# Splitting the output-projection weights into DRAM during the value-projection phase, earlier loading of the gate operands, and the buffers that feed the first output projection

A Trainium2 kernel in Tile, reviewed for correctness before it was run.

## The reference

~~~python
import jax, jax.numpy as jnp
from jax import lax
import numpy as np
D_MODEL = 1024
BATCH = 1
SEQ = 2048
DEPTH = 1
SB_HEAD_DIM = 64
SB_WIDTH = D_MODEL // 2
SB_HEADS = SB_WIDTH // SB_HEAD_DIM
GLA_HEADS = 4
GLA_WIDTH = D_MODEL - SB_WIDTH
GLA_DV = GLA_WIDTH // GLA_HEADS
GLA_DK = GLA_DV // 2
GLA_KEY_WIDTH = GLA_HEADS * GLA_DK
GLA_GATE_RANK = 16
GLA_GATE_NORMALIZER = 16.0
GLA_CHUNK = 64
Q_BLOCK = 128
D_FF = 2816
CONV_WIDTH = 3
EPS = 1e-6
IN_SPLITS = (SB_WIDTH, SB_WIDTH, SB_WIDTH,
             GLA_KEY_WIDTH, GLA_KEY_WIDTH, GLA_WIDTH,
             GLA_GATE_RANK, GLA_WIDTH)
IN_COLS = sum(IN_SPLITS)
kernel_name = "hybrid_stickbreak_gla_convffn"
def rms_norm(x, g):
    xf = x.astype(jnp.float32)
    y = xf * lax.rsqrt(jnp.mean(xf * xf, axis=-1, keepdims=True) + EPS)
    return (y * g.astype(jnp.float32)).astype(x.dtype)
def head_rms_norm(o, g):
    B, H, S, d = o.shape
    of = o.astype(jnp.float32)
    of = of * lax.rsqrt(jnp.mean(of * of, axis=-1, keepdims=True) + EPS)
    of = jnp.transpose(of, (0, 2, 1, 3)).reshape(B, S, H * d)
    return (of * g.astype(jnp.float32)).astype(o.dtype)
def to_heads(t, n_heads):
    B, S, W = t.shape
    return jnp.transpose(t.reshape(B, S, n_heads, W // n_heads), (0, 2, 1, 3))
def stick_breaking_attention(q, k, v):
    B, H, S, d = q.shape
    scale = d ** -0.5
    outs = []
    for i in range(S // Q_BLOCK):
        q0 = i * Q_BLOCK
        kn = q0 + Q_BLOCK
        z = jnp.einsum('bhqd,bhkd->bhqk', q[:, :, q0:kn], k[:, :, :kn]).astype(jnp.float32) * scale
        t_idx = q0 + jnp.arange(Q_BLOCK)[:, None]
        s_idx = jnp.arange(kn)[None, :]
        strict = s_idx < t_idx
        log1m = jnp.where(strict, -jax.nn.softplus(z), 0.0)
        after = lax.cumsum(log1m, axis=3, reverse=True) - log1m
        w = jnp.where(strict, jnp.exp(jax.nn.log_sigmoid(z) + after), 0.0)
        outs.append(jnp.einsum('bhqk,bhkd->bhqd', w.astype(v.dtype), v[:, :, :kn]))
    return jnp.concatenate(outs, axis=2)
def gla_chunked(q, k, v, log_a):
    B, H, S, dk = q.shape
    dv = v.shape[-1]
    C = GLA_CHUNK
    N = S // C
    f32 = jnp.float32
    qf = q.astype(f32).reshape(B, H, N, C, dk) * (dk ** -0.5)
    kf = k.astype(f32).reshape(B, H, N, C, dk)
    vf = v.astype(f32).reshape(B, H, N, C, dv)
    b = jnp.cumsum(log_a.astype(f32).reshape(B, H, N, C, dk), axis=3)
    b_last = b[:, :, :, -1:, :]
    q_dec = qf * jnp.exp(b)
    k_inv = kf * jnp.exp(-b)
    k_end = kf * jnp.exp(b_last - b)
    causal = jnp.tril(jnp.ones((C, C), dtype=f32))
    attn = jnp.einsum('bhnik,bhnjk->bhnij', q_dec, k_inv) * causal
    o_intra = jnp.einsum('bhnij,bhnjv->bhniv', attn, vf)
    chunk_kv = jnp.einsum('bhnck,bhncv->bhnkv', k_end, vf)
    decay = jnp.exp(b_last[:, :, :, 0, :])
    def step(state, inp):
        kv_n, dec_n = inp
        return dec_n[..., None] * state + kv_n, state
    init = jnp.zeros((B, H, dk, dv), dtype=f32)
    _, prev = lax.scan(step, init, (jnp.moveaxis(chunk_kv, 2, 0), jnp.moveaxis(decay, 2, 0)))
    prev = jnp.moveaxis(prev, 0, 2)
    o_inter = jnp.einsum('bhnck,bhnkv->bhncv', q_dec, prev)
    return (o_intra + o_inter).reshape(B, H, S, dv).astype(v.dtype)
def causal_depthwise_conv(u, w, bias):
    S = u.shape[1]
    up = jnp.pad(u, ((0, 0), (CONV_WIDTH - 1, 0), (0, 0)))
    out = bias
    for tap in range(CONV_WIDTH):
        out = out + w[tap] * up[:, tap:tap + S]
    return out
def setup_inputs(seed: int = 0) -> dict:
    key = jax.random.key(seed)
    ks = jax.random.split(key, 16)
    nrm = lambda k, shape, s: jax.random.normal(k, shape, dtype=jnp.float32) * s
    gain = lambda k, shape: 1.0 + 0.02 * jax.random.normal(k, shape, dtype=jnp.float32)
    return {
        "x": nrm(ks[0], (BATCH, SEQ, D_MODEL), 1.0),
        "attn_norm_g": gain(ks[1], (DEPTH, D_MODEL)),
        "w_in": nrm(ks[2], (DEPTH, D_MODEL, IN_COLS), D_MODEL ** -0.5),
        "w_gate_up": nrm(ks[3], (DEPTH, GLA_GATE_RANK, GLA_KEY_WIDTH), GLA_GATE_RANK ** -0.5),
        "b_gate_up": nrm(ks[4], (DEPTH, GLA_KEY_WIDTH), 0.1),
        "sb_out_g": gain(ks[5], (DEPTH, SB_WIDTH)),
        "gla_out_g": gain(ks[6], (DEPTH, GLA_WIDTH)),
        "w_out": nrm(ks[7], (DEPTH, D_MODEL, D_MODEL), D_MODEL ** -0.5),
        "ffn_norm_g": gain(ks[8], (DEPTH, D_MODEL)),
        "w_ffn_up": nrm(ks[9], (DEPTH, D_MODEL, 2 * D_FF), D_MODEL ** -0.5),
        "conv_w": nrm(ks[10], (DEPTH, CONV_WIDTH, 2 * D_FF), CONV_WIDTH ** -0.5),
        "conv_b": nrm(ks[11], (DEPTH, 2 * D_FF), 0.01),
        "w_ffn_down": nrm(ks[12], (DEPTH, D_FF, D_MODEL), D_FF ** -0.5),
        "final_norm_g": gain(ks[13], (D_MODEL,)),
    }
def reference(x, attn_norm_g, w_in, w_gate_up, b_gate_up, sb_out_g, gla_out_g, w_out,
              ffn_norm_g, w_ffn_up, conv_w, conv_b, w_ffn_down, final_norm_g):
    offsets = list(np.cumsum(IN_SPLITS)[:-1])
    for l in range(DEPTH):
        h = rms_norm(x, attn_norm_g[l])
        proj = h @ w_in[l]
        sb_q, sb_k, sb_v, g_q, g_k, g_v, g_lr, g_og = jnp.split(proj, offsets, axis=-1)
        o_sb = stick_breaking_attention(to_heads(sb_q, SB_HEADS), to_heads(sb_k, SB_HEADS),
                                        to_heads(sb_v, SB_HEADS))
        o_sb = head_rms_norm(o_sb, sb_out_g[l])
        log_a = jax.nn.log_sigmoid((g_lr @ w_gate_up[l] + b_gate_up[l]).astype(jnp.float32)) / GLA_GATE_NORMALIZER
        o_gla = gla_chunked(to_heads(g_q, GLA_HEADS), to_heads(g_k, GLA_HEADS),
                            to_heads(g_v, GLA_HEADS), to_heads(log_a, GLA_HEADS))
        o_gla = head_rms_norm(o_gla, gla_out_g[l]) * jax.nn.silu(g_og)
        x = x + jnp.concatenate([o_sb, o_gla], axis=-1) @ w_out[l]
        h = rms_norm(x, ffn_norm_g[l])
        u = causal_depthwise_conv(h @ w_ffn_up[l], conv_w[l], conv_b[l])
        a, val = jnp.split(u, 2, axis=-1)
        x = x + (jax.nn.silu(a) * val) @ w_ffn_down[l]
    return rms_norm(x, final_norm_g)
_drawn_inputs = setup_inputs
def setup_inputs(seed=0):
    import zlib
    import numpy as np
    out = dict(_drawn_inputs(seed))
    spreads = {}
    factors = {'b_gate_up': 3.629,
     'sb_out_g': 4.625,
     'gla_out_g': 7.774,
     'ffn_norm_g': 4.874,
     'conv_b': 8.0,
     'final_norm_g': 2.743}
    for name, (base, spread) in spreads.items():
        noise = np.random.default_rng([zlib.crc32(name.encode()), seed]).standard_normal(out[name].shape)
        drawn = base * np.exp(spread * noise) if base else spread * noise
        out[name] = __import__('jax').numpy.asarray(drawn.astype(out[name].dtype))
    for name, factor in factors.items():
        out[name] = (out[name] * factor).astype(out[name].dtype)
    return out
~~~

## The kernel before

This version passed the check below.

Parts that the change does not touch are left out, as marked.

~~~python
from contextlib import ExitStack
import concourse.bass as bass
import concourse.tile as tile
from concourse import mybir
from concourse.masks import make_identity
from concourse._compat import with_exitstack
F32 = mybir.dt.float32
F32R = mybir.dt.float32r
AF = mybir.ActivationFunctionType
ALU = mybir.AluOpType
AX = mybir.AxisListType
PSUM = bass.MemoryType.PSUM
DRAM = bass.MemoryType.DRAM
P = 128
D = 1024
KT = D // P
S = 2048
TB = 512
NB = S // TB
HD = 64
SBH = 8
NPAIR = 2
C = 64
DFF = 2816
NCH = DFF // P
EPS = 1e-6
NEG = -1e30
OFF_Q, OFF_K, OFF_V, OFF_GQK, OFF_GV, OFF_LR, OFF_OG = 0, 512, 1024, 1536, 2048, 2560, 2576
GROUPS = (8, 7, 7)
LAG = 5
SPAN = 1030.0
FILL = 4.0
FIRST = 4 * SBH + LAG + 4
LEAD = 4
PAIRS = (8 + LAG + 5, 16 + LAG + 5, 24 + LAG + 5)
GATED = {4: (2, 0), 5: (2, 1), 6: (3, 0), 7: (3, 1)}
LATE = {5: 3}
@with_exitstack
def hybrid_block_kernel(ctx, tc, x, attn_norm_g, w_in, w_gate_up, b_gate_up, sb_out_g,
# ... lines 40 to 47 left out
    const = ctx.enter_context(tc.tile_pool(name="const", bufs=1))
    dram = ctx.enter_context(tc.tile_pool(name="dram", bufs=1, space=DRAM))
    ident = const.tile([P, P], F32, name="ident")
    make_identity(nc, ident)
    nhalf = const.tile([P, 4], F32, name="nhalf")
    nc.vector.memset(nhalf, -0.5)
    one = const.tile([P, 1], F32, name="one")
    nc.vector.memset(one, 1.0)
    bgate = const.tile([P, NPAIR], F32, name="bgate")
    g_o = const.tile([P, KT], F32, name="g_o")
    dec = [const.tile([P, S // C], F32, name=f"dec{j}") for j in range(NPAIR)]
    qs = [[dram.tile([P, 2, TB], F32R, name=f"qs{h}_{b}") for b in range(NB)] for h in range(SBH)]
    kvs = [dram.tile([P, SBH, 2, TB], F32R, name=f"kvs{b}") for b in range(NB)]
    gs = [[dram.tile([3, P, TB], F32, name=f"gs{j}_{b}") for b in range(NB)] for j in range(NPAIR)]
    gvs = [dram.tile([TB, 512], F32, name=f"gvs{b}") for b in range(NB)]
    gon = [dram.tile([TB, 512], F32, name=f"gon{b}") for b in range(NB)]
    osc = [dram.tile([TB, D], F32, name=f"osc{b}") for b in range(NB)]
    wup = [[dram.tile([P, 2, KT, P], F32R, name=f"wup{s}_{c}") for c in range(NCH)] for s in range(2)]
    wdn = [[dram.tile([P, 2, 512], F32R, name=f"wdn{n}_{c}") for c in range(NCH)] for n in range(2)]
    wou = [[dram.tile([P, 2, 512], F32R, name=f"wou{n}_{c}") for c in range(KT)] for n in range(2)]
    def rstd_of(pool, ss, n, width, tag):
        ms = pool.tile([P, width], F32, tag=tag + "m", name=tag + "m")
        nc.gpsimd.tensor_scalar(out=ms, in0=ss, scalar1=1.0 / n, scalar2=EPS, op0=ALU.mult, op1=ALU.add)
        r = pool.tile([P, width], F32, tag=tag + "r", name=tag + "r")
        nc.gpsimd.tensor_tensor(out=r, in0=ms, in1=nhalf[:, :width], op=ALU.pow)
        return r
    def split_psum(hi, lo, ps, scale=None):
        if scale is None:
            nc.scalar.activation(hi, ps, AF.Copy)
            nc.vector.tensor_tensor(out=lo, in0=ps, in1=hi.bitcast(F32), op=ALU.subtract)
        else:
            nc.scalar.activation(hi, ps, AF.Identity, scale=scale)
            nc.vector.scalar_tensor_tensor(out=lo, in0=ps, scalar=scale, in1=hi.bitcast(F32),
                                           op0=ALU.mult, op1=ALU.subtract)
    def split_w(hi, lo, raw, eng=nc.gpsimd):
        nc.scalar.activation(hi, raw, AF.Copy)
        eng.tensor_tensor(out=lo, in0=raw, in1=hi.bitcast(F32), op=ALU.subtract)
    low = ctx.enter_context(tc.tile_pool(name="low", bufs=1))
    big = ctx.enter_context(tc.tile_pool(name="big", bufs=1))
    pc = ctx.enter_context(tc.tile_pool(name="pc", bufs=4, space=PSUM))
    def slot(n, shape, dtype, name):
        return big.tile(shape, dtype, tag=f"slot{n}", name=name)
    cp1 = ExitStack()
    c1 = ExitStack()
    if True:
        c1.enter_context(tc.tile_pool(name="rpad", bufs=1, side="right")).tile([P, 24], F32, name="rpad")
        def w_tile(shape, dtype, name):
            return low.tile(shape, dtype, tag="w", name=name, bufs=4)
        def raw_tile(shape, dtype, name):
            return low.tile(shape, dtype, tag="raw", name=name, bufs=2)
        def m1_tile(shape, dtype, name):
            return low.tile(shape, dtype, tag="m1", name=name)
        def n_tile(shape, name):
            return low.tile(shape, F32, tag="n", name=name)
        def n2_tile(shape, name):
            return low.tile(shape, F32, tag="n2", name=name)
        ev = c1.enter_context(tc.tile_pool(name="ev", bufs=2, side="right"))
        pt = cp1.enter_context(tc.tile_pool(name="pt", bufs=4, space=PSUM))
        hh, hl = ([[None] * 2 for _ in range(NB)] for _ in range(2))
        for n in (6, 7, 8, 9, 10, 11, 14, 15, 0, 1, 2, 3, 4, 5, 12, 13):
            b, u = n // 4, n % 2
            if n % 4 < 2:
                hh[b][u] = slot(n, [P, 4, TB], F32R, f"hh{b}_{u}")
            else:
                hl[b][u] = slot(n, [P, 4, TB], F32R, f"hl{b}_{u}")
        wv = w_in.rearrange("(k p) c -> p k c", p=P)
        def load_chunk(off):
            his, los = [], []
            for k2 in range(KT // 2):
                raw = raw_tile([P, 2, 512], F32, "raw")
                nc.sync.dma_start(out=raw, in_=wv[:, 2 * k2:2 * k2 + 2, off:off + 512])
                pair = w_tile([P, 2, 2, 512], F32R, "w")
                hi, lo = pair[:, 0], pair[:, 1]
                split_w(hi, lo, raw, nc.vector if k2 % 2 else nc.gpsimd)
                his += [hi[:, 0, :], hi[:, 1, :]]
                los += [lo[:, 0, :], lo[:, 1, :]]
            return his, los
        def mm_ps():
            return pc.tile([P, 512], F32, tag="c", name="mm")
        def mm_feat(w, b, f):
            ps = mm_ps()
            whi, wlo = w
            fs = slice(f * P, (f + 1) * P)
            for k in range(KT):
                nc.tensor.matmul(ps, whi[k][:, fs], hh[b][k // 4][:, k % 4, :], start=(k == 0), stop=False)
                nc.tensor.matmul(ps, whi[k][:, fs], hl[b][k // 4][:, k % 4, :], start=False, stop=False)
                nc.tensor.matmul(ps, wlo[k][:, fs], hh[b][k // 4][:, k % 4, :], start=False, stop=(k == KT - 1))
            return ps
        def mm_tok(w, b, t):
            ps = mm_ps()
            whi, wlo = w
            ts = slice(t * P, (t + 1) * P)
            for k in range(KT):
                nc.tensor.matmul(ps, hh[b][k // 4][:, k % 4, ts], whi[k], start=(k == 0), stop=False)
                nc.tensor.matmul(ps, hh[b][k // 4][:, k % 4, ts], wlo[k], start=False, stop=False)
                nc.tensor.matmul(ps, hl[b][k // 4][:, k % 4, ts], whi[k], start=False, stop=(k == KT - 1))
            return ps
        def gv_block(w, b):
            for t in range(4):
                ps = mm_tok(w, b, t)
                gt = ev.tile([P, 2, TB], F32, tag="ev", name="gt")[:, 0]
                nc.scalar.activation(gt, ps, AF.Copy)
                nc.sync.dma_start(out=gvs[b][t * P:(t + 1) * P, :], in_=gt)
        with tc.tile_pool(name="xp", bufs=2, side="right") as xp, tc.tile_pool(name="sm", bufs=2, side="right") as sm:
            gat = m1_tile([P, D], F32, "gat")
            def prep(b):
                for t in range(4):
                    xt = xp.tile([P, D], F32, tag="xt", name="xt")
                    r0 = b * TB + t * P
                    nc.sync.dma_start(out=xt, in_=x[r0:r0 + P, :])
                    if r0 == 0:
                        nc.scalar.dma_start(out=gat, in_=attn_norm_g.to_broadcast([P, D]))
                    xn = xp.tile([P, D], F32, tag="xn", name="xn")
                    ss = sm.tile([P, 1], F32, tag="ss", name="ss")
                    nc.scalar.activation(xn, xt, AF.Square, accum_out=ss)
                    r = rstd_of(sm, ss, D, 1, "n")
                    nc.vector.scalar_tensor_tensor(out=xn, in0=xt, scalar=r, in1=gat, op0=ALU.mult, op1=ALU.mult)
                    for k4 in range(2):
                        tp = pt.tile([P, 4, P], F32, tag="tp", name="tp")
# ... lines 167 to 171 left out
                        split_psum(dh, dl, tp)
            prep(0)
            w = load_chunk(OFF_GV)
            for b in range(NB):
                if b + 1 < NB:
                    prep(b + 1)
                gv_block(w, b)
        nc.sync.dma_start(out=bgate, in_=b_gate_up.rearrange("o (j p) -> p (o j)", p=P))
        nc.sync.dma_start(out=g_o[:, 0:4], in_=sb_out_g.rearrange("o (j p) -> p (o j)", p=P))
        nc.sync.dma_start(out=g_o[:, 4:8], in_=gla_out_g.rearrange("o (j p) -> p (o j)", p=P))
        with tc.tile_pool(name="lr", bufs=2, side="right") as lp, tc.tile_pool(name="lc", bufs=1, side="right") as lc:
            lraw = lc.tile([P, KT, 16], F32, name="lraw")
            nc.sync.dma_start(out=lraw, in_=wv[:, :, OFF_LR:OFF_LR + 16])
            lw = lc.tile([P, KT, 2, 16], F32R, name="lw")
            split_w(lw[:, :, 0, :], lw[:, :, 1, :], lraw)
            gur = lc.tile([96, 256], F32, name="gur")
            for u in range(6):
                nc.sync.dma_start(out=gur[16 * u:16 * (u + 1), :], in_=w_gate_up)
            gu = lc.tile([96, 256], F32R, name="gu")
            nc.scalar.activation(gu, gur, AF.Copy)
            nc.vector.tensor_tensor(out=gu[64:96, :], in0=gur[64:96, :], in1=gu[64:96, :].bitcast(F32),
                                    op=ALU.subtract)
            mask = lc.tile([P, TB], F32, name="mask")
            nc.vector.memset(mask, 1.0)
            nc.vector.memset(mask.rearrange("p (n c) -> p n c", c=P)[:, :, 0:1], 0.0)
            w = load_chunk(OFF_GQK)
            for b in range(NB):
                pl = mm_ps()
                for k in range(KT):
                    lk = lw[:, k].rearrange("p l r -> p (l r)")
                    nc.tensor.matmul(pl[0:32, :], lk, hh[b][k // 4][:, k % 4, :], start=(k == 0), stop=False)
                    nc.tensor.matmul(pl[0:32, :], lk, hl[b][k // 4][:, k % 4, :], start=False, stop=(k == KT - 1))
                lr = lp.tile([96, TB], F32R, tag="lr", name="lr", bufs=1)
                nc.scalar.activation(lr[0:32, :], pl[0:32, :], AF.Copy)
                nc.scalar.activation(lr[64:96, :], pl[0:32, :], AF.Copy)
                nc.vector.tensor_tensor(out=lr[32:64, :], in0=pl[0:32, :], in1=lr[0:32, :].bitcast(F32),
                                        op=ALU.subtract)
                pq0 = mm_feat(w, b, 0)
                for j in range(NPAIR):
                    pg = mm_ps()
                    nc.tensor.matmul(pg, gu[:, j * P:(j + 1) * P], lr, start=True, stop=True)
                    bj = bgate[:, j:j + 1]
                    e0 = lp.tile([P, TB], F32, tag="e0", name="e0")
                    nc.scalar.activation(e0, pg, AF.Abs, bias=bj)
                    nc.scalar.activation(e0, e0, AF.Exp, scale=-1.0)
                    nc.scalar.activation(e0, e0, AF.Ln, bias=one)
                    la = lp.tile([P, TB], F32, tag="la", name="la")
                    nc.vector.tensor_scalar(out=la, in0=pg, scalar1=bj, scalar2=0.0, op0=ALU.add, op1=ALU.min)
                    nc.vector.tensor_tensor(out=la, in0=la, in1=e0, op=ALU.subtract)
                    bc = lp.tile([P, TB], F32, tag="bc", name="bc")
                    nc.vector.tensor_tensor_scan(out=bc, data0=mask, data1=la, initial=0.0,
                                                 op0=ALU.mult, op1=ALU.add)
                    bcn = bc.rearrange("p (n c) -> p n c", c=P)
                    bl, bm = la, e0
                    nc.vector.tensor_tensor(out=bl.rearrange("p (n c) -> p n c", c=P),
                                            in0=bcn[:, :, P - 1:P].to_broadcast([P, 4, P]), in1=bcn,
                                            op=ALU.subtract)
                    nc.vector.tensor_tensor(out=bm.rearrange("p (n c) -> p n c", c=P), in0=bcn,
                                            in1=bcn[:, :, C - 1:C].to_broadcast([P, 4, P]), op=ALU.subtract)
                    eb = lp.tile([P, TB], F32, tag="eb", name="eb")
                    nc.scalar.activation(eb, bm, AF.Exp, scale=1.0 / 16)
# ... lines 233 to 238 left out
                    nc.scalar.activation(dj[:, :, 0], bcn[:, :, C - 1], AF.Exp, scale=1.0 / 16)
                    nc.gpsimd.tensor_copy(out=dj[:, :, 1], in_=eb.rearrange("p (n c) -> p n c", c=P)[:, :, P - 1])
                    pq = pq0 if j == 0 else mm_feat(w, b, j)
                    nc.vector.scalar_tensor_tensor(out=eb, in0=pq, scalar=float(HD ** -0.5), in1=eb,
                                                   op0=ALU.mult, op1=ALU.mult)
                    nc.sync.dma_start(out=gs[j][b][0], in_=eb)
                    pk = mm_feat(w, b, 2 + j)
                    nc.vector.tensor_tensor(out=en, in0=pk, in1=en, op=ALU.mult)
                    nc.sync.dma_start(out=gs[j][b][1], in_=en)
                    nc.vector.tensor_tensor(out=ee, in0=pk, in1=ee, op=ALU.mult)
                    nc.sync.dma_start(out=gs[j][b][2], in_=ee)
        cg = ExitStack()
        gl = cg.enter_context(tc.tile_pool(name="gl", bufs=2, side="right"))
        gst = cg.enter_context(tc.tile_pool(name="gst", bufs=1, side="right"))
        gvr = m1_tile([P, 2, 512], F32, "gv")
        gmask = n_tile([P, 2, P], "gmask")
        nc.vector.memset(gmask, 1.0)
        nc.gpsimd.affine_select(out=gmask, in_=gmask, pattern=[[0, 2], [1, P]], compare_op=ALU.is_ge,
                                fill=0.0, base=0, channel_multiplier=-1)
        sts = [[gst.tile([P, P], F32, name=f"S{j}_{i}") for i in range(3)] for j in range(NPAIR)]
        qbd = [gst.tile([P, 2, P], F32, name=f"qbd{i}") for i in range(3)]
        kTs = [[gst.tile([P, P], F32R, name=f"kT{i}{l}") for l in range(2)] for i in range(2)]
        am2 = n2_tile([P, 2, 2, P], "am")
        ams = [am2[:, i] for i in range(2)]
        for zt in [*qbd, am2, *(sts[j][0] for j in range(NPAIR))]:
            nc.vector.memset(zt.bitcast(F32), 0.0)
        def three(out, a, b, start, stop):
            (ah, al), (bh, bl) = a, b
            nc.tensor.matmul(out, ah, bh, start=start, stop=False)
            nc.tensor.matmul(out, ah, bl, start=False, stop=False)
            nc.tensor.matmul(out, al, bh, start=False, stop=stop)
        def gla():
            cnt = 0
            scur = [0, 0]
            for i in range(NB):
                for t in range(4):
                    gv = gvr[:, t % 2, :]
                    nc.sync.dma_start(out=gv, in_=gvs[i][t * P:(t + 1) * P])
                    gvh = gl.tile([P, 512], F32R, tag="gvh", name="gvh", bufs=2)
                    gvl = gl.tile([P, 512], F32R, tag="gvl", name="gvl", bufs=1)
                    split_w(gvh, gvl, gv)
                    ts = slice(t * P, (t + 1) * P)
                    og = gl.tile([P, 4, P], F32, tag="og", name="og", bufs=1)
                    for j in range(NPAIR):
                        g3 = gl.tile([P, 2, P], F32, tag="g3", name="g3")
# ... lines 284 to 291 left out
                        psa = pt.tile([P, 512], F32, tag="tp", name="psa")
                        kis = [gl.tile([P, P], F32R, tag=f"ki{l}", name="kis", bufs=1) for l in range(2)]
                        split_w(*kis, ki, nc.vector)
                        qbs = [gl.tile([P, 2, P], F32R, tag=f"qb{l}", name="qbs", bufs=1) for l in range(2)]
# ... lines 296 to 304 left out
                        pkv = pt.tile([P, 256], F32, tag="tp", name="pkv")
# ... lines 306 to 317 left out
                        po = pt.tile([P, 512], F32, tag="tp", name="po")
# ... lines 319 to 323 left out
                        ss = gl.tile([P, 2], F32, tag="gss", name="gss")
                        if cnt == 1:
                            gl.tile([P, 16], F32, tag="pad", name="glpad", bufs=1)
                        jk = gl.tile([P, P], F32, tag="jk", name="jk", bufs=1)
# ... lines 328 to 335 left out
        def qk_group(w, b, f, is_q):
            ps = mm_feat(w, b, f)
            up, dn = slice(0, HD), slice(HD, P)
            if is_q:
                for a, src in enumerate((up, dn)):
                    t2 = ev.tile([P, 2, TB], F32R, tag="ev", name="q2")
# ... lines 342 to 347 left out
            else:
                t2 = ev.tile([P, 2, TB], F32R, tag="ev", name="k2")
# ... lines 350 to 353 left out
        def v_group(w, b, t):
            ps = mm_tok(w, b, t)
            vt = ev.tile([P, SBH, 2, HD], F32R, tag="ev", name="vt")
# ... lines 357 to 378 left out
        def og_group(b, t):
# ... lines 380 to 389 left out
            ge = ev.tile([P, 2, TB], F32, tag="ev", name="ge")
# ... lines 391 to 396 left out
    bc_ = ctx.enter_context(tc.tile_pool(name="bc", bufs=1))
    at = ctx.enter_context(tc.tile_pool(name="at", bufs=2))
    pz = ctx.enter_context(tc.tile_pool(name="pz", bufs=2, space=PSUM))
    pt = ctx.enter_context(tc.tile_pool(name="ptb", bufs=1, space=PSUM))
    pa = ctx.enter_context(tc.tile_pool(name="pa", bufs=1, space=PSUM))
    class Ring:
        def __init__(self, items):
            self.items, self.n = list(items), 0
        def next(self):
            self.n += 1
            return self.items[(self.n - 1) % len(self.items)]
    identr = bc_.tile([P, P], F32R, name="identr")
    mbias = bc_.tile([P, P], F32R, name="mbias")
    mring = Ring([bc_.tile([P, TB + 1], F32, name=f"mt{i}") for i in range(2)])
    bc_.tile([P, 16], F32, name="bcpad")
# ... lines 412 to 439 left out
    def attention_steps(blocks, rings, behind=1, banks=None):
# ... lines 441 to 444 left out
        def make_weights(u, t):
# ... lines 446 to 460 left out
            z = pz.tile([P, TB], F32, tag="z", name="z")
# ... lines 462 to 479 left out
            if c > 0:
                cy = at.tile([P, 1], F32, tag=f"cy{t}", name="cy")
# ... lines 482 to 485 left out
        def transpose_weights(u, kb):
# ... lines 487 to 491 left out
            tp = pool.tile([P, 4, P], F32, tag=tag, name="tp")
# ... lines 493 to 498 left out
        def weigh(u, kb, wh, wl, cs):
# ... lines 500 to 502 left out
            if hd["acc"] is None:
                hd["acc"] = pa.tile([P, TB], F32, tag="acc", name="acc")
# ... lines 505 to 513 left out
        def finish(u, asb):
            i, h, c = units[u]
            tp = pz.tile([P, 4, P], F32, tag="z", name="tpf")
# ... lines 517 to 523 left out
            if u == 0:
                at.tile([P, 16], F32, tag="pad", name="atpad", bufs=1)
            ss = at.tile([P, 4], F32, tag="ss", name="ss")
# ... lines 527 to 532 left out
        N = 4 * len(units)
# ... lines 534 to 550 left out
    cc = ctx.enter_context(tc.tile_pool(name="cc", bufs=1))
    cwb = cc.tile([P, 4, 2 * NCH], F32, name="cwb")
    cw, cb = cwb[:, 0:3, :], cwb[:, 3, :]
    crow = c1.enter_context(tc.tile_pool(name="crow", bufs=1, side="right")).tile([2 * NCH, 4, P], F32, name="crow")
    nc.sync.dma_start(out=crow[:, 0:3, :], in_=conv_w.rearrange("k (n p) -> n k p", p=P))
    nc.sync.dma_start(out=crow[:, 3, :], in_=conv_b.rearrange("o (n p) -> (o n) p", p=P))
    qk1 = c1.enter_context(tc.tile_pool(name="q1", bufs=1, side="right")).tile([P, 2, 2, TB], F32R, name="qk1")
    q1, kv1 = qk1[:, 0], qk1[:, 1]
    early, shared = early_memory(q1, kv1)
    def o_feat(b, f, psum, tag, ot=None):
# ... lines 561 to 566 left out
        tp = psum.tile([P, 4, P], F32, tag=tag, name="tpo")
# ... lines 568 to 572 left out
    def gated_rows(n):
        hi, lo = (slot(6 + 2 * n + u, [P, 4, TB], F32R, f"g{n}_{u}") for u in range(2))
        return [(hi[:, k, :], lo[:, k, :]) for k in range(4)]
    first = attention_steps([0], early, behind=2, banks=(pc, "c"))
    gring = Ring([])
    oT = {}
    steps = 0
    for b in range(NB):
        for t in range(4):
            if (b, t) == (1, 0):
                tpc = pc.tile([P, 4, 2 * NCH], F32, tag="c", name="tpc")
# ... lines 584 to 586 left out
            for part, _ in enumerate(og_group(b, t)):
                if b > 0:
                    if steps < (16 * (b - 1) + 4 * t + part + 1) * FIRST // 46:
                        next(first, None)
                        steps += 1
                    for f, when in enumerate(PAIRS):
                        if f not in oT and steps >= when:
                            oT[f] = o_feat(0, f, pc, "c")
                for f, row in GATED.items():
                    if f not in oT and (b, t) >= row:
                        oT[f] = o_feat(0, f, pc, "c", ot=ots[f % 4])
            if (b, t) == (1, 3):
                gring.items += gated_rows(0)
                a4 = slot(4, [P, 4, TB], F32, "wtC")
                w45 = slot(5, [P, 2, 2, TB], F32R, "ws45")
                wsr.items += [w45[:, 0], w45[:, 1]]
                ots = [a4[:, k, :].rearrange("p (t q) -> p t q", t=4) for k in range(4)]
            elif (b, t) == (2, 3):
                gring.items += gated_rows(1)
                wraw = slot(11, [P, 4, TB], F32, "wraw")
                wsplit = slot(10, [P, 4, TB], F32R, "wsplit")
    for _ in first:
        pass
    wmore = slot(14, [P, 4, TB], F32R, "wmore")
    ahead = [Ring([wraw[:, k, :] for k in range(4)]),
             Ring([m[:, 2 * u:2 * u + 2, :] for m in (wsplit, wmore) for u in range(2)])]
    del wsr.items[2:]
    c1.close()
    rings, o2 = later_memory(*shared[:-1], a4, shared[-1])
    otring = Ring([o2[:, n, :].bitcast(F32).rearrange("p (t q) -> p t q", t=4) for n in range(2)])
    wu = ctx.enter_context(tc.tile_pool(name="wu", bufs=2))
    wd = ctx.enter_context(tc.tile_pool(name="wd", bufs=3))
    cp = ctx.enter_context(tc.tile_pool(name="cp", bufs=2))
    sm = ctx.enter_context(tc.tile_pool(name="sm3", bufs=4))
    g_f = cc.tile([P, KT], F32, name="g_f")
    nc.sync.dma_start(out=g_f, in_=ffn_norm_g.rearrange("o (j p) -> p (o j)", p=P))
    halo = [cc.tile([P, 2 * NCH, 2], F32, name=f"halo{i}") for i in range(2)]
    hadd = cc.tile([P, 2 * NCH, 2], F32, name="hadd")
    x1 = [slot(12 + u, [P, 2, D], F32, f"x1_{u}") for u in range(2)]
    h2h, h2l = [], []
    ur = Ring([w_tile([P, 2, KT, P], F32R, f"u{n}") for n in range(3)])
    d01 = w_tile([P, 2, 2, 512], F32R, "d01")
    dr = Ring([d01[:, 0], d01[:, 1], m1_tile([P, 2, 512], F32R, "d2")])
    drt = wd.tile([P, 2, 512], F32, tag="draw", name="draw", bufs=1)
    drr = Ring([drt[:, 0, :], drt[:, 1, :]])
    gfin = []
    wuv = w_ffn_up.rearrange("(k p) (s c) -> p s k c", p=P, s=2)
# ... lines 634 to 636 left out
    def after_attention():
        if done < total:
            return False
        if not spare:
            spare.extend(slot(n, [P, 4, TB], F32R, f"dw{n}") for n in range(3))
            dr.items += [m[:, 2 * u:2 * u + 2, :] for m in spare for u in range(2)]
        return True
    def accumulate(lhs, w_rows, kept, b, squares=None, extra=None, stagger=False, rstds=None, rows=None, first=None,
                   final=False):
        G = len(lhs)
        if rows is None:
            rows = range(G)
        for n in range(2):
            alone = False if n == 0 and first else after_attention()
            ns = slice(n * 512, (n + 1) * 512)
            banks = ((pa, "acc"), (pt, "tp"), (pz, "z"), (pz, "z")) if alone else ((pc, "c"),) * 4
            accs = [pool.tile([P, 512], F32, tag=tag, name=f"d{t}") for t, (pool, tag) in enumerate(banks)]
            def load(ci):
                at_ = kept[n][rows[ci]]
                pair = first[1].next() if n == 0 and first else dr.next()
                if b > 0:
                    nc.sync.dma_start(out=pair.bitcast(F32), in_=at_.bitcast(F32))
                else:
                    raw = first[0].next() if n == 0 and first else drr.next()
                    nc.sync.dma_start(out=raw, in_=w_rows[rows[ci] * P:(rows[ci] + 1) * P, ns])
                    split_w(pair[:, 0, :], pair[:, 1, :], raw, nc.vector if first and n == 0 and ci % 2 else nc.gpsimd)
                    nc.gpsimd.dma_start(out=at_.bitcast(F32), in_=pair.bitcast(F32))
                whi, wlo = pair[:, 0, :], pair[:, 1, :]
                return whi, wlo
            def mm(ci, ts_, w):
                gh, gw = lhs[ci]
                whi, wlo = w
                for t in ts_:
                    ts = slice(t * P, (t + 1) * P)
                    nc.tensor.matmul(accs[t], gh[:, ts], whi, start=(ci == 0), stop=False)
                    nc.tensor.matmul(accs[t], gh[:, ts], wlo, start=False, stop=False)
                    nc.tensor.matmul(accs[t], gw[:, ts], whi, start=False, stop=(ci == G - 1))
            w0, w1 = load(0), load(1)
            mm(0, (0, 1, 2), w0)
            yield 1.9
            mm(1, (0, 1, 2), w1)
            yield 1.9
            mm(0, (3,), w0)
            mm(1, (3,), w1)
            if extra is not None and n == 1:
                extra(n, 1, G)
            yield 1.3
            R = 3 if n == 1 and stagger else 0
            for ci in range(2, G - R):
                mm(ci, range(4), load(ci))
                if extra is not None:
                    extra(n, ci, G)
                yield 2.6
            tail = [(ci, load(ci)) for ci in range(G - R, G)]
            for t in range(4):
                for ci, w in tail:
                    mm(ci, (t,), w)
                if extra is not None and 0 < t <= R:
                    extra(n, G - R + t - 1, G)
                xs = x1t(t)[:, ns]
                nc.vector.tensor_tensor(out=xs, in0=accs[t], in1=xs, op=ALU.add)
                if squares is not None:
                    jk = cp.tile([P, TB], F32, tag="sg", name="jk", bufs=1)
# ... lines 700 to 703 left out
                    else:
                        r = rstds[0][:, t:t + 1]
                        nc.vector.tensor_tensor(out=r, in0=squares[:, t, 1:2], in1=squares[:, t, 0:1], op=ALU.add)
                        if final:
                            root(r)
                        else:
                            nc.gpsimd.tensor_tensor(out=r, in0=r, in1=nhalf[:, 0:1], op=ALU.pow)
                if R:
                    yield 0.65 * R
    def root(r):
        y = sm.tile([P, 2], F32, tag="rt", name="rt", bufs=4)
# ... lines 715 to 719 left out
    def ffn(b, oT, rows, nextT):
        def load_x(u):
            r0 = b * TB + u * 2 * P
            nc.sync.dma_start(out=x1[u], in_=x[r0:r0 + 2 * P, :].rearrange("(t p) d -> p t d", p=P))
        def previous(n, ci, G):
            if n == 0 and 2 <= ci < 6:
                results[-1](ci - 2)
                if ci % 2:
                    load_x(ci // 2 - 1)
        def remaining(n, ci, G):
            if n == 0 and ci in LATE:
                f = LATE[ci]
                oT[order.index(f)] = o_feat(0, f, pz, "z")
        if b == 0:
            load_x(0)
            load_x(1)
        sq1 = sm.tile([P, 4, 2], F32, tag="sq1", name="sq1", bufs=2)
        r1 = sm.tile([P, 4], F32, tag="r1", name="r1", bufs=1)
        r2 = sm.tile([P, 4], F32, tag="r2", name="r2", bufs=2)
        rs1, rs2 = ([r[:, t:t + 1] for t in range(4)] for r in (r1, r2))
        last = b + 1 == NB
        yield from accumulate(oT, w_out, wou, b, squares=sq1, stagger=True, rstds=[r1], rows=rows,
                              extra=previous if b > 0 else remaining, first=None if b > 0 else ahead)
        if b == 0:
            h2h.extend(slot(10 + u, [P, 4, TB], F32R, f"h2h{u}") for u in range(2))
            h2l.extend(slot(14 + u, [P, 4, TB], F32R, f"h2l{u}") for u in range(2))
        yield FILL
        dgs = []
        for t in range(4):
            dg = cc.tile([P, P], F32, tag=f"dg{t}", name="dg")
            nc.vector.tensor_scalar(out=dg, in0=ident, scalar1=rs1[t], scalar2=None, op0=ALU.mult)
            dgs.append(dg)
        for k in range(KT):
            tp = pc.tile([P, 4, P], F32, tag="c", name="tpu")
            for t in range(4):
                nc.tensor.matmul(tp[:, t, :], x1t(t)[:, k * P:(k + 1) * P], dgs[t], start=True, stop=True)
            split_psum(h2h[k // 4][:, k % 4, :], h2l[k // 4][:, k % 4, :], tp.rearrange("p t q -> p (t q)"),
                       scale=g_f[:, k:k + 1])
            yield 0.9
        hcur, hprev = halo[b % 2], halo[(b + 1) % 2]
        if b > 0:
# ... lines 761 to 763 left out
            nc.vector.tensor_tensor(out=hadd[:, :, 1], in0=hprev[:, :, 1], in1=cw[:, 0, :], op=ALU.mult)
        ch0 = 0
        sq2 = sm.tile([P, 4, 2], F32, tag="sq2", name="sq2", bufs=2)
        for gi, G in enumerate(GROUPS):
            gts = []
            for c in range(ch0, ch0 + G):
                cs = []
                for s in range(2):
                    pair = ur.next()
                    whi, wlo = pair[:, 0], pair[:, 1]
                    if b > 0:
                        nc.sync.dma_start(out=pair.bitcast(F32), in_=wup[s][c].bitcast(F32))
                    else:
                        raw = wu.tile([P, KT, P], F32, tag="uraw", name="uraw")
# ... lines 778 to 780 left out
                    ps = pc.tile([P, TB], F32, tag="c", name="ups")
                    for k in range(KT):
# ... lines 783 to 785 left out
                        nc.tensor.matmul(ps, wlo[:, k, :], hk, start=False, stop=(k == KT - 1))
                        if k == KT // 2 - 1:
                            yield 2.6
                    n = s * NCH + c
                    ct = cp.tile([P, TB], F32, tag="ct", name="ct", bufs=4)
                    nc.scalar.activation(ct, ps, AF.Identity, bias=cb[:, n:n + 1], scale=cw[:, 2, n:n + 1])
                    if b + 1 < NB:
                        nc.scalar.activation(hcur[:, n, :], ps[:, TB - 2:TB], AF.Copy)
                    if b > 0:
                        nc.gpsimd.tensor_tensor(out=ct[:, 0:2], in0=ct[:, 0:2], in1=hadd[:, n, :], op=ALU.add)
                    nc.vector.scalar_tensor_tensor(out=ct[:, 1:TB], in0=ps[:, 0:TB - 1], scalar=cw[:, 1, n:n + 1],
                                                   in1=ct[:, 1:TB], op0=ALU.mult, op1=ALU.add)
                    nc.vector.scalar_tensor_tensor(out=ct[:, 2:TB], in0=ps[:, 0:TB - 2], scalar=cw[:, 0, n:n + 1],
                                                   in1=ct[:, 2:TB], op0=ALU.mult, op1=ALU.add)
                    cs.append(ct)
                    yield 2.6
                ca, cv = cs
                sg = cp.tile([P, TB], F32, tag="sg", name="sg", bufs=1)
                nc.scalar.activation(sg, ca, AF.Sigmoid)
                nc.vector.tensor_tensor(out=ca, in0=sg, in1=ca, op=ALU.mult)
                nc.vector.tensor_tensor(out=cv, in0=ca, in1=cv, op=ALU.mult)
                gh, gw = gring.next()
                nc.scalar.activation(gh, cv, AF.Copy)
                nc.vector.tensor_tensor(out=gw, in0=cv, in1=gh.bitcast(F32), op=ALU.subtract)
                gts.append((gh, gw))
            final = gi == len(GROUPS) - 1
            if final and last:
                nc.scalar.activation(sq2[:, 3, 0:1], gts[-1][0][:, 0:1].bitcast(F32), AF.Square)
                nc.scalar.activation(sq2[:, 3, 1:2], sq2[:, 3, 0:1], AF.Sqrt)
            extra = None
            if final and b + 1 < NB:
                def extra(n, ci, G):
                    if ci == G - 1 or n == 1:
                        nextT.append(o_feat(b + 1, len(nextT), *((pc, "c") if done == total else (pz, "z"))))
            yield from accumulate(gts, w_ffn_down[ch0 * P:(ch0 + G) * P, :], [w[ch0:ch0 + G] for w in wdn], b, squares=sq2 if final else None,
                                  extra=extra, stagger=final and last, rstds=[r2], final=final and last)
            ch0 += G
        while b + 1 < NB and len(nextT) < KT:
            nextT.append(o_feat(b + 1, len(nextT), *((pc, "c") if done == total else (pz, "z"))))
        if b == 0:
            gfin.append(wu.tile([P, D], F32, tag="uraw", name="gfin"))
            nc.sync.dma_start(out=gfin[0], in_=final_norm_g.rearrange("(o d) -> o d", o=1).to_broadcast([P, D]))
            dr.items += [wu.tile([P, 2, 512], F32R, tag="uraw", name="d3"),
                         wd.tile([P, 2, 512], F32R, tag="draw", name="d4", bufs=1)]
        def result(t):
            r0 = b * TB + t * P
            for n in range(2):
                ns = slice(n * 512, (n + 1) * 512)
                yt = cp.tile([P, 512], F32, tag="ct", name="yt", bufs=4)
                xs = x1t(t)[:, ns]
                if last and n == 0:
                    nc.vector.tensor_tensor(out=xs, in0=xs, in1=gfin[0][:, ns], op=ALU.mult)
                    nc.scalar.activation(yt, xs, AF.Copy, scale=rs2[t])
                else:
                    nc.vector.scalar_tensor_tensor(out=yt, in0=xs, scalar=rs2[t], in1=gfin[0][:, ns],
                                                   op0=ALU.mult, op1=ALU.mult)
# ... lines 842 to 866 left out
_INS = ["x", "attn_norm_g", "w_in", "w_gate_up", "b_gate_up", "sb_out_g", "gla_out_g", "w_out",
        "ffn_norm_g", "w_ffn_up", "conv_w", "conv_b", "w_ffn_down", "final_norm_g"]
_OUTS = [((1, S, D), "float32")]
def kernel(**inputs):
# ... lines 871 to 877 left out
    for name in _INS:
        a = _np.ascontiguousarray(inputs[name])
        arrays[f"in_{name}_dram"] = a
        args.append(nc.dram_tensor(f"in_{name}_dram", a.shape, _mybir.dt.from_np(a.dtype), kind="ExternalInput").ap())
    for i, (shape, dtype) in enumerate(_OUTS):
        dt = _mybir.dt.from_np(_np.dtype(dtype))
        args.append(nc.dram_tensor(f"out_{i}_dram", shape, dt, kind="ExternalOutput").ap())
# ... lines 885 to 889 left out
~~~

## The change

The high/low split of `w_out` moves out of the first block's output projection into the value-projection phase, where each of the sixteen `gv_block` trips splits one 128 by 512 piece and stores it in `wou`. Every later output projection then only loads ready pairs, and the first one gets eight landing buffers in slots 10, 11, 14 and 15 instead of raw and split staging. The gate weights, gate bias and output gains are loaded during the same phase, so that the query/key projection need not wait for them.

~~~diff
--- before.py
+++ after.py
@@ -141,15 +141,41 @@
                 nc.tensor.matmul(ps, hh[b][k // 4][:, k % 4, ts], whi[k], start=(k == 0), stop=False)
                 nc.tensor.matmul(ps, hh[b][k // 4][:, k % 4, ts], wlo[k], start=False, stop=False)
                 nc.tensor.matmul(ps, hl[b][k // 4][:, k % 4, ts], whi[k], start=False, stop=(k == KT - 1))
             return ps
+        def split_ahead(raw, pair, src, dst):
+            nc.scalar.dma_start(out=raw, in_=src)
+            split_w(pair[:, 0, :], pair[:, 1, :], raw)
+            nc.gpsimd.dma_start(out=dst.bitcast(F32), in_=pair.bitcast(F32))
         def gv_block(w, b):
             for t in range(4):
+                i = 4 * b + t
+                split_ahead(n2_tile([P, 512], "sraw"),
+                            sp.tile([P, 2, 512], F32R, tag="spair", name="spair"),
+                            w_out[(i // 2) * P:(i // 2 + 1) * P, (i % 2) * 512:(i % 2 + 1) * 512], wou[i % 2][i // 2])
                 ps = mm_tok(w, b, t)
                 gt = ev.tile([P, 2, TB], F32, tag="ev", name="gt")[:, 0]
                 nc.scalar.activation(gt, ps, AF.Copy)
                 nc.sync.dma_start(out=gvs[b][t * P:(t + 1) * P, :], in_=gt)
-        with tc.tile_pool(name="xp", bufs=2, side="right") as xp, tc.tile_pool(name="sm", bufs=2, side="right") as sm:
+        cl = ExitStack()
+        lc = cl.enter_context(tc.tile_pool(name="lc", bufs=1, side="right"))
+        lw = lc.tile([P, KT, 2, 16], F32R, name="lw")
+        gu = lc.tile([96, 256], F32R, name="gu")
+        lraw = lc.tile([P, KT, 16], F32, name="lraw")
+        gur = lc.tile([96, 256], F32, name="gur")
+        def gate_operands():
+            nc.sync.dma_start(out=lraw, in_=wv[:, :, OFF_LR:OFF_LR + 16])
+            split_w(lw[:, :, 0, :], lw[:, :, 1, :], lraw)
+            for u in range(6):
+                nc.sync.dma_start(out=gur[16 * u:16 * (u + 1), :], in_=w_gate_up)
+            nc.scalar.activation(gu, gur, AF.Copy)
+            nc.vector.tensor_tensor(out=gu[64:96, :], in0=gur[64:96, :], in1=gu[64:96, :].bitcast(F32),
+                                    op=ALU.subtract)
+            nc.sync.dma_start(out=bgate, in_=b_gate_up.rearrange("o (j p) -> p (o j)", p=P))
+            nc.sync.dma_start(out=g_o[:, 0:4], in_=sb_out_g.rearrange("o (j p) -> p (o j)", p=P))
+            nc.sync.dma_start(out=g_o[:, 4:8], in_=gla_out_g.rearrange("o (j p) -> p (o j)", p=P))
+        with tc.tile_pool(name="xp", bufs=2, side="right") as xp, tc.tile_pool(name="sm", bufs=2, side="right") as sm, \
+                tc.tile_pool(name="sp", bufs=1) as sp:
             gat = m1_tile([P, D], F32, "gat")
             def prep(b):
                 for t in range(4):
                     xt = xp.tile([P, D], F32, tag="xt", name="xt")
@@ -174,25 +200,13 @@
             w = load_chunk(OFF_GV)
             for b in range(NB):
                 if b + 1 < NB:
                     prep(b + 1)
+                if b == 1:
+                    gate_operands()
                 gv_block(w, b)
-        nc.sync.dma_start(out=bgate, in_=b_gate_up.rearrange("o (j p) -> p (o j)", p=P))
-        nc.sync.dma_start(out=g_o[:, 0:4], in_=sb_out_g.rearrange("o (j p) -> p (o j)", p=P))
-        nc.sync.dma_start(out=g_o[:, 4:8], in_=gla_out_g.rearrange("o (j p) -> p (o j)", p=P))
-        with tc.tile_pool(name="lr", bufs=2, side="right") as lp, tc.tile_pool(name="lc", bufs=1, side="right") as lc:
-            lraw = lc.tile([P, KT, 16], F32, name="lraw")
-            nc.sync.dma_start(out=lraw, in_=wv[:, :, OFF_LR:OFF_LR + 16])
-            lw = lc.tile([P, KT, 2, 16], F32R, name="lw")
-            split_w(lw[:, :, 0, :], lw[:, :, 1, :], lraw)
-            gur = lc.tile([96, 256], F32, name="gur")
-            for u in range(6):
-                nc.sync.dma_start(out=gur[16 * u:16 * (u + 1), :], in_=w_gate_up)
-            gu = lc.tile([96, 256], F32R, name="gu")
-            nc.scalar.activation(gu, gur, AF.Copy)
-            nc.vector.tensor_tensor(out=gu[64:96, :], in0=gur[64:96, :], in1=gu[64:96, :].bitcast(F32),
-                                    op=ALU.subtract)
-            mask = lc.tile([P, TB], F32, name="mask")
+        with tc.tile_pool(name="lr", bufs=2, side="right") as lp:
+            mask = lp.tile([P, TB], F32, tag="mask", name="mask", bufs=1)
             nc.vector.memset(mask, 1.0)
             nc.vector.memset(mask.rearrange("p (n c) -> p n c", c=P)[:, :, 0:1], 0.0)
             w = load_chunk(OFF_GQK)
             for b in range(NB):
@@ -246,8 +260,9 @@
                     nc.vector.tensor_tensor(out=en, in0=pk, in1=en, op=ALU.mult)
                     nc.sync.dma_start(out=gs[j][b][1], in_=en)
                     nc.vector.tensor_tensor(out=ee, in0=pk, in1=ee, op=ALU.mult)
                     nc.sync.dma_start(out=gs[j][b][2], in_=ee)
+        cl.close()
         cg = ExitStack()
         gl = cg.enter_context(tc.tile_pool(name="gl", bufs=2, side="right"))
         gst = cg.enter_context(tc.tile_pool(name="gst", bufs=1, side="right"))
         gvr = m1_tile([P, 2, 512], F32, "gv")
@@ -602,15 +617,13 @@
                 wsr.items += [w45[:, 0], w45[:, 1]]
                 ots = [a4[:, k, :].rearrange("p (t q) -> p t q", t=4) for k in range(4)]
             elif (b, t) == (2, 3):
                 gring.items += gated_rows(1)
-                wraw = slot(11, [P, 4, TB], F32, "wraw")
-                wsplit = slot(10, [P, 4, TB], F32R, "wsplit")
+                wsplit = [slot(n, [P, 4, TB], F32R, f"ws{n}") for n in (10, 11)]
     for _ in first:
         pass
-    wmore = slot(14, [P, 4, TB], F32R, "wmore")
-    ahead = [Ring([wraw[:, k, :] for k in range(4)]),
-             Ring([m[:, 2 * u:2 * u + 2, :] for m in (wsplit, wmore) for u in range(2)])]
+    wsplit += [slot(n, [P, 4, TB], F32R, f"ws{n}") for n in (14, 15)]
+    ahead = Ring([m[:, 2 * u:2 * u + 2, :] for m in wsplit for u in range(2)])
     del wsr.items[2:]
     c1.close()
     rings, o2 = later_memory(*shared[:-1], a4, shared[-1])
     otring = Ring([o2[:, n, :].bitcast(F32).rearrange("p (t q) -> p t q", t=4) for n in range(2)])
@@ -640,9 +653,9 @@
         if not spare:
             spare.extend(slot(n, [P, 4, TB], F32R, f"dw{n}") for n in range(3))
             dr.items += [m[:, 2 * u:2 * u + 2, :] for m in spare for u in range(2)]
         return True
-    def accumulate(lhs, w_rows, kept, b, squares=None, extra=None, stagger=False, rstds=None, rows=None, first=None,
+    def accumulate(lhs, w_rows, kept, split, squares=None, extra=None, stagger=False, rstds=None, rows=None, first=None,
                    final=False):
         G = len(lhs)
         if rows is None:
             rows = range(G)
@@ -652,15 +665,15 @@
             banks = ((pa, "acc"), (pt, "tp"), (pz, "z"), (pz, "z")) if alone else ((pc, "c"),) * 4
             accs = [pool.tile([P, 512], F32, tag=tag, name=f"d{t}") for t, (pool, tag) in enumerate(banks)]
             def load(ci):
                 at_ = kept[n][rows[ci]]
-                pair = first[1].next() if n == 0 and first else dr.next()
-                if b > 0:
+                pair = first.next() if n == 0 and first else dr.next()
+                if split:
                     nc.sync.dma_start(out=pair.bitcast(F32), in_=at_.bitcast(F32))
                 else:
-                    raw = first[0].next() if n == 0 and first else drr.next()
+                    raw = drr.next()
                     nc.sync.dma_start(out=raw, in_=w_rows[rows[ci] * P:(rows[ci] + 1) * P, ns])
-                    split_w(pair[:, 0, :], pair[:, 1, :], raw, nc.vector if first and n == 0 and ci % 2 else nc.gpsimd)
+                    split_w(pair[:, 0, :], pair[:, 1, :], raw)
                     nc.gpsimd.dma_start(out=at_.bitcast(F32), in_=pair.bitcast(F32))
                 whi, wlo = pair[:, 0, :], pair[:, 1, :]
                 return whi, wlo
             def mm(ci, ts_, w):
@@ -737,9 +750,9 @@
         r1 = sm.tile([P, 4], F32, tag="r1", name="r1", bufs=1)
         r2 = sm.tile([P, 4], F32, tag="r2", name="r2", bufs=2)
         rs1, rs2 = ([r[:, t:t + 1] for t in range(4)] for r in (r1, r2))
         last = b + 1 == NB
-        yield from accumulate(oT, w_out, wou, b, squares=sq1, stagger=True, rstds=[r1], rows=rows,
+        yield from accumulate(oT, w_out, wou, True, squares=sq1, stagger=True, rstds=[r1], rows=rows,
                               extra=previous if b > 0 else remaining, first=None if b > 0 else ahead)
         if b == 0:
             h2h.extend(slot(10 + u, [P, 4, TB], F32R, f"h2h{u}") for u in range(2))
             h2l.extend(slot(14 + u, [P, 4, TB], F32R, f"h2l{u}") for u in range(2))
@@ -816,9 +829,9 @@
             if final and b + 1 < NB:
                 def extra(n, ci, G):
                     if ci == G - 1 or n == 1:
                         nextT.append(o_feat(b + 1, len(nextT), *((pc, "c") if done == total else (pz, "z"))))
-            yield from accumulate(gts, w_ffn_down[ch0 * P:(ch0 + G) * P, :], [w[ch0:ch0 + G] for w in wdn], b, squares=sq2 if final else None,
+            yield from accumulate(gts, w_ffn_down[ch0 * P:(ch0 + G) * P, :], [w[ch0:ch0 + G] for w in wdn], b > 0, squares=sq2 if final else None,
                                   extra=extra, stagger=final and last, rstds=[r2], final=final and last)
             ch0 += G
         while b + 1 < NB and len(nextT) < KT:
             nextT.append(o_feat(b + 1, len(nextT), *((pc, "c") if done == total else (pz, "z"))))
~~~

## The check

The check is the build for the chip, then a run in the instruction-level simulator with its race detector on. The run must end, and the outputs must be finite and agree with the reference within bounds. The ways it can end:

A. it passes
B. a data race: two accesses to the same memory (SBUF, PSUM or DRAM) that nothing orders, a PSUM bank conflict among them
C. a semaphore race: a wait that different increments can meet, or an increment or clear that is not ordered with a wait and can change what the wait sees
D. deadlock or hang: instructions wait on each other for ever, whether the build finds the cycle, the simulator stops, or the run times out
E. NaN or inf turns up in an output or on the way
F. wrong values: finite, but they differ from the reference by more than the check allows
G. a read of memory that was never written or still holds another tile's data, or an access out of bounds
H. the build refuses the kernel: no space, an operand or instruction that the hardware rules do not allow, or a check of the builder such as low-precision accumulation
I. the chip stops the program with an error

## The review, before the run

**SBUF space (least trusted).** The new peak is the value-projection phase. Bytes per partition, assuming 32-byte padding:
- Left side: `const` 896. `low` is 48128: `w` 32768, `raw` 8192, `m1` 4096, `n` 1024, `n2` 2048. `big` is 131072, which brings the left side to 180096. The new `sp` adds 4096.
- Right side: `rpad` 96, `ev` 8192, `lc` 3584, `xp` 16384, `sm` 192, which is 28448.

The total is 212640. The Trainium skill's "SBUF — State Buffer" page gives about 208 KiB usable, or 212992. About 350 bytes remain, less whatever the builder reserves.

The feed-forward phase, which already built, comes to about 212576 by the same count, so the limit is at least near there. The layout is consistent with that budget: `sraw` borrows the existing `n2` slot (512 floats, the same as `am2`), and `mask` moved to `lp`. The `lr` phase total is unchanged, because `mask` only changes pool. A hidden larger `n` tile would shift both phases alike.

**Pool order.** The right side opens `ev`, `lc`, `xp`, `sm`, closes `sm` and `xp`, opens and closes `lr`, and then runs `cl.close()` before `gl`. That is last in, first out. `sp` is the top of the left side and closes before `bc_` opens. Memory crossing from one side to the other was already relied on after `c1.close()`.

**`sraw` and `spair`, one buffer each, 16 trips.** The scalar-queue DMA writes `sraw`. The ACT copy and the GpSimd subtract read it, and the next DMA waits for both through the slot release. `spair` is written by ACT and GpSimd and read by the GpSimd DMA, so the next trip's first write waits for that DMA. Every wait points at an earlier trip, so there is no cycle. `am2` takes `n2` after the sixteenth release and is zeroed by its own memset.

**`wou` in DRAM.** With `i = 4 * b + t` from 0 to 15, `wou[i % 2][i // 2]` receives rows `(i // 2) * P` and columns `(i % 2) * 512`. That covers all 2 by 8 tiles once. The reader uses `kept[n][rows[ci]]`, with `n` the column half and `rows[ci]` the row block, which is the same mapping. The read on the sync queue depends on the GpSimd-queue write through the DRAM tile. The old code ordered its block-0 write and block-1 read the same way.

**Landing ring.** Four slots of two pairs give eight items, and `G` is 8 at `n == 0`, so no item repeats. Slots 10 and 11 hold `hl[2]`, last read by `og_group(2, 3)`, and they are claimed after it. Slots 14 and 15 hold `hl[3]`, claimed after the whole gating loop. Slot 15 is newly used in between, and nothing long-lived could sit there, because `h2l` already took it in block 0. `h2h` and `h2l` are allocated after the accumulation, so their first writes wait for its matmuls.

**Python.** `first` is now a `Ring` with no `__len__`, so `n == 0 and first` is true. `split` is passed as `True` for `w_out` and `b > 0` for `w_down`, which keeps block 0 of `w_down` on the split-and-store path. `sp` is bound before `gv_block` runs. The shown body of `accumulate` no longer uses `b`; four unseen lines around the square sums are unlikely to.

**Gate operands.** `lw`, `gu`, `bgate` and `g_o` are written once at `b == 1`, before every reader. `lc` outlives the `lr` loop. `mask` is written before the scans.

**PSUM and semaphores.** No bank, matmul flag or hand-written semaphore changes.

**Numerics.** The copy and subtract are the same; some pieces only move from the Vector engine to GpSimd. Loading an F32R pair by bitcast DMA is the path that later blocks already used.

Chances: A 83%, B 2%, C 1%, D 4%, E 1%, F 2%, G 1%, H 5%, I 1%.

Forecast: A.

## The result

The version passed the check. It also gave the right result on a Trainium2 chip.

## Which parts matter

Each of these was run through the same check:

- the change without its part at lines 145 to 147 (from `def gv_block(w, b):`) of the kernel before: produced NaN or inf ("NonfiniteError: wou1_6_231 has 131072 nan elements, 100%")
- the change without its part at lines 741 to 820 (from `yield from accumulate(oT, w_out, wou, b, squares=sq1, stagger=True, rs`) of the kernel before: passed the check

## Why

**The sixteen writes of `wou` are the only ones.** After the change the output projection passes `True` for `split`, so `load` always takes `nc.sync.dma_start(out=pair.bitcast(F32), in_=at_.bitcast(F32))`. The branch that splits and stores never runs for `w_out`.

The run without the `gv_block` part confirms this for one tile: "wou1_6_231 has 131072 nan elements, 100%". That number is 128 · 2 · 512, one whole `wou` tile, and the simulator fills unwritten memory with NaN. A missing write therefore appears there as NaN, and the full version leaves no such gap because `i = 4 * b + t` runs over 0 to 15 and names each of the 2 by 8 tiles once.

**The pieces must match as well as exist.** Tile `wou[i % 2][i // 2]` gets row block `i // 2` and column half `i % 2`, and the reader asks for `kept[n][rows[ci]]` with the half first. Exchanging the two halves in the source slice alone would give finite wrong values (not run).

**Write before read.** The store goes out on the GpSimd queue and the load on the sync queue. `wou` tiles come from a pool, so the dependency on the DRAM tile becomes a wait. The kernel before already relied on this from its block-0 stores to its later loads.

**The `True` argument is not what keeps the result right.** The run that leaves out both call changes passed. There `b` stands in for `split`, so block 0 splits `w_out` again through `drr`, lands the `n == 0` half in the new ring and the `n == 1` half in `dr`, and stores both to `wou` a second time. For `w_ffn_down`, `b` and `b > 0` have the same truth value. The early split is then done twice, and the result was still right.

**Single staging buffers.** `sraw` and `spair` have one buffer each.
- In code order, the ACT copy and GpSimd subtract of one trip hold `sraw`, and the next trip's scalar-queue DMA is the waiter.
- The GpSimd store of one trip holds `spair`, and the next trip's ACT copy waits for it.

Holders come earlier than waiters in both cases, so these two slots make no cycle by themselves. After the last trip `am2` takes the same `n2` slot and is zeroed by its own memset.

**Landing buffers.** Slots 10, 11, 14 and 15 with two pairs each give eight items, and `G` is 8 with `n == 0`, so none is reused inside the pass. Slots 10 and 11 are claimed after `og_group(2, 3)`, and 14 and 15 after the whole gating loop. `h2h` and `h2l` take the same slots only after the accumulation. A shorter ring would make later loads wait for matmuls, as long as those matmuls come earlier in code order (not run).

**Lifetimes.** `lc` is opened before `xp` and closed by `cl.close()` after `lr` has closed. `lw` and `gu`, written at `b == 1`, stay in place through the query/key loop, and these right-side pools are released last in, first out.

**Not settled.** The build shows that the layout fits, but not by how much. The estimate of about 350 spare bytes is arithmetic on padded sizes. No run isolates the landing slots or the move of the gate operands, and no timing is shown, so the gain is not established.

## On a chip

The version also gave the right result on a Trainium2 chip, so no difference is known. One ordering that the result depends on is the store and load of `wou` on different queues: by the Trainium skill's "DMA: Bandwidth & Descriptors" page only the full completion count orders two DMAs, so that wait must stand on the chip too. How many chip runs were made is not shown.

## The review in hindsight

The forecast was right. What decided it was working the index both ways: "That covers all 2 by 8 tiles once", followed by the check that `kept[n][rows[ci]]` uses the same order.

The count of landing items against `G` and the backward direction of the single-buffer waits closed the next two doubts. Space, named as the least trusted place, was summed to a close fit, and the build accepted it.

One thing could have been said more plainly. With `split` set to `True`, nothing else writes `wou`, so every weight the output projection reads rests on the coverage argument. The run without the `gv_block` part shows a tile left unwritten.

## What to carry to other kernels

When a change moves the production of stored data to an earlier phase and turns the old producer into a plain load, enumerate every tile the new loop writes and match its index, rows and columns with the reader's. The run without the new writes shows that a missing one surfaces as NaN in the DRAM tile in this simulator, which fills unwritten memory with NaN; a write to the wrong tile or from the wrong slice need not show that way. Then separate the parts that correctness needs from those that only avoid repeated work: leaving out the argument that skips the second split still passed.
